# A change to a kernel

A Trainium2 kernel in raw Bass. Each change is traced through the code before it is run; then its result is given, and at the end why.

## The inputs

From the reference program:

~~~python
D_MODEL = 1024
BATCH = 1
SEQ = 512
DEPTH = 1
HEAD_DIM = 64
RWKV_HEADS = 16
RWKV_DIM = RWKV_HEADS * HEAD_DIM
DECAY_LORA = 64
AAA_LORA = 64
GATE_LORA = 160
GN_EPS = HEAD_DIM * 1e-5
RWKV_IN = 3 * RWKV_DIM + DECAY_LORA + AAA_LORA + GATE_LORA
DIL_GROUPS = ((128, 1), (512, 4), (2048, 16))
HEADS_PER_GROUP = 4
ATTN_HEADS = 3 * HEADS_PER_GROUP
ATTN_DIM = ATTN_HEADS * HEAD_DIM
ATTN_OUT_DIM = HEADS_PER_GROUP * HEAD_DIM
IN_SPLITS = (RWKV_DIM, RWKV_DIM, RWKV_DIM, DECAY_LORA, AAA_LORA, GATE_LORA,
             ATTN_DIM, ATTN_DIM, ATTN_DIM, D_MODEL, D_MODEL)
N_IN = RWKV_IN + 3 * ATTN_DIM + 2 * D_MODEL
MEM_LEN = 256
XATTN_HEADS = 4
XATTN_HEAD_DIM = D_MODEL // XATTN_HEADS
FFN_DIM = 4 * D_MODEL
NORM_EPS = 1e-6
DEPTH_2 = 2
F_WIDTH = D_MODEL
F_GROUP_DIM = 128
F_GROUPS = F_WIDTH // F_GROUP_DIM
RET_HEADS = 4
RET_DK = D_MODEL // RET_HEADS
RET_DV = D_MODEL // RET_HEADS
RET_QK = RET_HEADS * RET_DK
RET_V = RET_HEADS * RET_DV
CHUNK = 128
N_MOD = 6
def setup_inputs(seed=0):
    out = dict(first_inputs(seed))
    for name, value in second_inputs(seed + 1).items():
        if name != "x":
            out[name + "_2"] = value
    return out
def setup_inputs(seed=0):
    import zlib
    import numpy as np
    out = dict(_drawn_inputs(seed))
    spreads = {}
    factors = {'norm_mix_g': 3.945,
     'w2': 3.452,
     'a0': 4.133,
     'k_k': 5.35,
     'k_a': 3.173,
     'gn_w': 8.0,
     'gn_b': 8.0,
     'norm_x_g': 8.0,
     'norm_mem_g': 8.0,
     'norm_ffn_g': 3.089,
     'norm1_g_2': 7.319,
     'norm2_g_2': 6.045,
     'conv_b_2': 6.457,
     'final_g_2': 2.843}
    for name, (base, spread) in spreads.items():
        noise = np.random.default_rng([zlib.crc32(name.encode()), seed]).standard_normal(out[name].shape)
        drawn = base * np.exp(spread * noise) if base else spread * noise
        out[name] = __import__('jax').numpy.asarray(drawn.astype(out[name].dtype))
    for name, factor in factors.items():
        out[name] = (out[name] * factor).astype(out[name].dtype)
    return out
~~~

## The kernel

This version passes the check below. Parts that the changes do not touch are left out, as marked.

~~~python
from contextlib import ExitStack
import numpy as np
import concourse.bass as bass
from concourse import mybir
P = 128
F32 = mybir.dt.float32
F32R = mybir.dt.float32r
ALU = mybir.AluOpType
ACT = mybir.ActivationFunctionType
AX_X = mybir.AxisListType.X
D = 1024
S = 512
M = 256
KT = D // P
TC = S // P
CH = 64
NC = S // CH
PAIRS = 8
# ... lines 19 to 55 left out
class Plan:
# ... lines 57 to 101 left out
    def beside_attention(self, first, last):
        for t in range(self.stages[first][0], self.stages[last][1]):
# ... lines 104 to 122 left out
def make_plan():
    p = Plan()
    p.split("n_mix", "A1", 8, None)
# ... lines 126 to 130 left out
    for q in range(PAIRS):
# ... lines 132 to 151 left out
    before = "x_out"
# ... lines 153 to 156 left out
        before = f"down{c}"
# ... lines 158 to 172 left out
        before = f"ret_out{l}"
# ... lines 174 to 178 left out
    while len(p.source) % RING:
# ... lines 180 to 182 left out
def build_program(nc, plan, ap, out):
# ... lines 184 to 187 left out
        for i, (u, _, _) in enumerate(T["blocks"]):
# ... lines 189 to 198 left out
    with ctx:
# ... lines 200 to 202 left out
        def sem(name):
            if name not in sems:
                sems[name] = ctx.enter_context(nc.semaphore(name))
            return sems[name]
# ... lines 207 to 235 left out
            return a
        def prm(name, j=0, n=1):
            return params[:, PCOL[name][0] + j:PCOL[name][0] + j + n]
        def tab(name):
            return table[:, TCOL[name][0]:TCOL[name][1]]
# ... lines 241 to 246 stand in the diff
        base = free_at[0]
        free_at[0] = 0
        RAW = take(2, 520)
        LORA = take(S)
        GD = take(2, S)
# ... lines 252 to 254 left out
        SW, W, WI, WX, A_, KK, YC, BO0 = (take(S) for _ in range(8))
# ... lines 256 to 258 left out
        BX0, KX0, VX0, AX0, LAB, LAK, TX, TTX = (take(NC, P) for _ in range(8))
# ... lines 260 to 262 left out
        AZ = take(NC, 2, CH)
# ... lines 264 to 270 left out
        ARs, BXs, KXs, VXs, AXs, BOs = (AR0, AR1), (BX0, BX1), (KX0, KX1), (VX0, VX1), (AX0, AX1), (BO0, BO1)
        X0X, MCX, SX = LAK, TX, LAB
# ... lines 273 to 303 left out
        HAS_SINE = DFT[:, 896:897]
# ... lines 305 to 325 left out
        FRAW = take(2, 528)
        CONV = take(2, 2, S)
        y_scratch = nc.dram_tensor("y_scratch", (PAIRS - 1, P, S), F32).ap()
# ... lines 329 to 353 left out
        def slot_pieces(it, part):
            n = sum(sum(x) for x in SLOTS[:it]) + sum(SLOTS[it][:part])
# ... lines 356 to 359 left out
        def slot_units(it, part):
            at, end = {}, slot_pieces(it, part)[-1]
            for j, t in enumerate(NOW[0] + NOW[1]):
                for i, (u, _, _) in enumerate(tiles[t]["blocks"]):
                    at[u] = KT * j + i
            return max([min(at)] + [u + RING for u in at if at[u] <= end])
        assert sum(map(sum, SLOTS)) == KT * (len(NOW[0]) + len(NOW[1])) and sum(map(sum, SLOTS[:8])) == KT * len(NOW[0])
        def tile_done(eng, t):
            eng.wait_ge(sem("tile_done"), t + 1)
# ... lines 369 to 383 stand in the diff
        EVACS = {e: sum(1 for _, x in STEPS if x == e) for e in "av"}
        def emptied(eng, name, p):
            n = INDEX[name]
            e = STEPS[n][1]
            eng.wait_ge(sem("rw_emptied_" + e), p * EVACS[e] + sum(1 for _, x in STEPS[:n + 1] if x == e))
        def made(eng, name, p):
            eng.wait_ge(sem("rw_made"), p * len(STEPS) + INDEX[name] + 1)
        def rbank(name, p):
            return banks[5 + (p * len(STEPS) + INDEX[name]) % 3]
        SIDE = [(n, 0) for n in ("zw", "za", "ks", "kb", "bo")]
        for p in range(PAIRS + 1):
            for n in ("mn", "zw", "vs", "vb", "za", "ks", "zg", "kb", "bo"):
                q = p - 1 if n in ("mn", "vs", "vb", "zg") else p + 1
                if 0 <= q < PAIRS and (p, q) != (PAIRS, PAIRS):
# ... lines 398 to 404 left out
        def side_made(eng, name, p):
            eng.wait_ge(sem("side_made"), sum(1 for n, _ in SIDE[:SIDE_AT[name, p] + 1] if n not in ("kb", "vb")))
        def rsqrt(n):
            return stats[:, n % 2, :]
        def beside(p):
            if p + 2 < PAIRS:
                return list(range(*stages[f"rkv{p + 2}"]))
            t = stages["gate_a"][0] + 4 * (p + 2 - PAIRS)
            return list(range(t, t + 4))
# ... lines 414 to 419 left out
        def squares_before(name):
            return sum(FULL + 2 * TAIL if n in CLOSED else KT for n in NORMS[:NORMS.index(name)])
# ... lines 422 to 431 left out
            return [(t, n, spare_slots(name)), (t, n, 3)] if name != "out" else [(t, n, 0)] * 2
        def spare_slots(name):
            t0, t1 = stages[CLOSED[name]][0] + FULL, stages[CLOSED[name]][1] - 1
            return RING - 1 - tiles[t1]["blocks"][-1][0] + tiles[t0]["blocks"][0][0]
        REQUESTS = [(None, TC)]
# ... lines 437 to 443 stand in the diff
        for l in range(LAYERS):
            if l:
                REQUESTS += half_requests(f"n1_{l}")
            for hd in range(XH):
                before = f"ret_k{l}_{hd + 1}" if hd + 1 < XH else f"ret_g{l}_{hd}"
                REQUESTS += [(stages[before][1] - 1, TC)]
            REQUESTS += half_requests(f"n2_{l}")
        REQUESTS += half_requests("out")
        @block.sync
        def _(sp):
# ... lines 454 to 468 left out
            pieces = [(0, 0, 4), (0, 4, 8), (1, 0, 2), (1, 2, 4), (1, 4, 6), (1, 6, 8)]
            for h, j0, j1 in pieces:
                sp.wait_ge(sem("y_done"), KT * h + j1)
                sp.dma_start(out[:, j0:j1, half_cols(h)], H[:, j0:j1, half_cols(h)]).then_inc(sem("stored"), 16)
            sp.wait_ge(sem("stored"), 16 * len(pieces))
        @block.gpsimd
        def _(pool):
            done = [0]
            def low_weights(end):
                for u in range(done[0], min(end, n_units)):
# ... lines 479 to 487 left out
                done[0] = max(done[0], min(end, n_units))
            nc.gpsimd.memset(exponent[:], -0.5).then_inc(sem("exponent_set"), 1)
            pool.wait_ge(sem("exponent_set"), 1)
            for r, (t, cols, *ahead) in enumerate(REQUESTS):
# ... lines 492 to 500 left out
        def _(pe):
            seen = {"low": 0, "weights": 0}
            def tile(t, first_conv, n=S, only=None, half=None, norm=None):
                T = tiles[t]
                if T["previous"] is not None and not only and half != 1:
                    evacuated(pe, T["previous"])
                if norm and half == 1 and not only:
                    pe.wait_ge(sem("half_taken"), half_tile(norm, t - stages[CLOSED[norm]][0]) + 1)
                cols = slice(0, n) if half is None else half_cols(half)
                late = KT if conv[first_conv][3] == half_cols(0) and half != 0 else 0
                src = acts[T["src"]]
                dst = banks[bank_of(t)]
                for i, (u, col, k) in enumerate(T["blocks"]):
                    if only is not None and i != only:
                        continue
                    if u + 1 > seen["weights"]:
                        pe.wait_ge(sem("w_low"), u + 1)
                        seen["weights"] = u + 1
                    made = first_conv + late + k + 1
                    if made > seen["low"]:
                        pe.wait_ge(sem("low_done"), made)
                        seen["low"] = made
                    s = u % RING
                    first, last = i == 0, i == len(T["blocks"]) - 1
                    if T["rows"]:
                        w = T["width"]
                        xs = [src[:, q, k, T["token"] * P:(T["token"] + 1) * P] for q in range(2)]
                        wh, wl = w_hi[:, s, col:col + w], w_lo[:, s, col:col + w]
                        o = dst[:, 0:w]
                        nc.tensor.matmul(o, xs[0], wh, start=first, stop=False)
                        nc.tensor.matmul(o, xs[0], wl, start=False, stop=False)
                        mm = nc.tensor.matmul(o, xs[1], wh, start=False, stop=last)
                    else:
                        wh, wl = w_hi[:, s, col:col + P], w_lo[:, s, col:col + P]
                        xh, xl = src[:, 0, k, cols], src[:, 1, k, cols]
                        o = dst[:, cols]
                        nc.tensor.matmul(o, wh, xh, start=first, stop=False)
                        nc.tensor.matmul(o, wh, xl, start=False, stop=False)
                        mm = nc.tensor.matmul(o, wl, xh, start=False, stop=last)
                    if last_block[u] == (t, i) and not last and half != 0:
                        mm.then_inc(sem("unit_used"), 1)
                if last and half != 0:
                    mm.then_inc(sem("tile_done"), 1)
                elif last and norm:
                    mm.then_inc(sem("half_done"), 1)
# ... lines 546 to 641 left out
            def together(ts, split):
                for k in range(len(tiles[ts[0]]["blocks"]) if ts else 0):
                    for t in ts:
                        tile(t, splits[split][0], only=k)
# ... lines 646 to 654 left out
            def gate_tile(name, split, j, blocks=range(KT)):
                for k in blocks:
                    tile(plan.gates[name][0][j], splits[split][0], only=k)
# ... lines 658 to 663 left out
            stage("qk0", "n_mix", opened=3)
            together(range(*stages["v0"]), "n_mix")
            def slot(it, part):
                for n in slot_pieces(it, part):
                    tile((NOW[0] + NOW[1])[n // KT], splits["n_mix"][0], only=n % KT)
            def scores(it):
# ... lines 670 to 672 left out
                else:
                    pe.wait_ge(sem("low_done"), splits["n_mix"][1])
# ... lines 675 to 708 left out
            def next_blocks(i, blocks):
                for k in blocks:
                    tile(stages["rkv1"][0] + i, splits["n_mix"][0], only=k)
# ... lines 712 to 729 left out
            def start_group(name, p):
                n = p * len(STEPS) + INDEX[name] - 3
                if n >= 0:
                    emptied(pe, STEPS[n % len(STEPS)][0], n // len(STEPS))
                return rbank(name, p)
            def expanded(name, p, h, lhs, rhs, w=P):
                b = start_group(name, p)
                for i in range(4):
                    c = 4 * h + i
                    mm = nc.tensor.matmul(b[:, w * i:w * (i + 1)], lhs[:, c, :], rhs(c), start=True, stop=True)
                mm.then_inc(sem("rw_made"), 1)
# ... lines 741 to 745 left out
            def side(name, p):
# ... lines 747 to 754 left out
                elif name == "za":
                    mm = nc.tensor.matmul(b[:], LW_DA[64:128, :], LORA[64:128, :], start=True, stop=True)
                elif name == "zg":
# ... lines 758 to 760 left out
                elif name in ("ks", "vs"):
# ... lines 762 to 766 left out
                elif name in ("kb", "vb"):
                    spread(b, per=2)
                    return
                elif name == "bo":
                    pe.wait_ge(sem("rw_rk"), p + 1)
                    mm = nc.tensor.matmul(b[:], heads, RK, start=True, stop=True)
                else:
                    emptied(pe, "Y", p)
                    mm = nc.tensor.matmul(b[:], heads, YK, start=True, stop=True)
                mm.then_inc(sem("side_made"), 1)
            n_mix = splits["n_mix"][0]
# ... lines 778 to 780 left out
            next_blocks(1, range(0, 2))
            side("za", 0)
            next_blocks(1, range(2, KT))
            side("ks", 0)
            next_blocks(2, range(0, 5))
# ... lines 786 to 798 stand in the diff
                    if more:
# ... lines 800 to 813 stand in the diff
                expanded("kM0", p, 0, KX, lambda c: AR[:, c, :, :])
                pieces(2)
                pe.wait_ge(sem("rw_tt0"), 2 * p + 2)
                turned("tT1", p, 1, TTX)
                expanded("kM1", p, 1, KX, lambda c: AR[:, c, :, :])
                pieces(1)
# ... lines 820 to 834 stand in the diff
                        elif l == 2:
                            turned(f"tV{h}", p, h, VX)
                        elif l == 3:
                            turned(f"tK{h}", p, h, KX)
                        elif l == 4:
                            emptied(pe, f"tV{h}", p)
                            expanded(f"Z{h}", p, h, LAK, lambda c: VC[:, c, :], CH)
                        emptied(pe, f"P{l}{h}", p)
                        if l > 1:
                            emptied(pe, f"X{l - 1}{h}", p)
                        else:
                            emptied(pe, f"tA{h}", p)
                        expanded(f"D{l}{h}", p, h, TTX, lambda c: AX[:, c, :])
                        if l == 2 and h == 0:
                            side("vb", p - 1)
                    if l == 1:
                        side("vs", p - 1)
                        pieces(1)
                    elif l == 2:
                        pieces(2)
                    elif l == 3:
                        ahead_side("ks")
# ... lines 857 to 873 stand in the diff
                    emptied(pe, f"TAX{h}", p)
                    expanded(f"RM{h}", p, h, AX, lambda c: RM[:, c, :, :])
                for h in range(2):
                    emptied(pe, f"tK{h}", p)
                    b = start_group(f"N{h}", p)
# ... lines 879 to 884 left out
                ahead_side("bo")
                b = start_group("scan", p)
                emptied(pe, "N1", p)
                for c in range(1, NC - 1):
# ... lines 889 to 891 left out
                    pieces(2 if c in (1, 2, 4) else 1)
                b = start_group("Y", p)
                pe.wait_ge(sem("rw_sx"), 2 * p + 1)
                for c in range(NC):
                    if c == NC // 2:
                        pe.wait_ge(sem("rw_sx"), 2 * p + 2)
                    o = b[:, CH * c:CH * (c + 1)]
                    nc.tensor.matmul(o, X0X[:, c, :], RM[:, c, 0, :], start=True, stop=False)
                    mm = nc.tensor.matmul(o, VX[:, c, :], MRK[:, c, :], start=False, stop=(c == 0))
# ... lines 901 to 907 stand in the diff
            tile(t0 + 1, splits["y_attn"][0])
            side("vs", PAIRS - 1)
            tile(t0 + 2, splits["y_attn"][0])
            tile(t0 + 3, splits["y_attn"][0])
            side("vb", PAIRS - 1)
            side("zg", PAIRS - 1)
            for t in range(t0 + 4, t1):
                tile(t, splits["y_attn"][0])
            stage("gate_r", "n_mix")
            stage("rwkv_out", "y_rwkv")
            for i, t in enumerate(range(*stages["mix_out"])):
                for k in range(KT):
                    if i == 4 and k == 4:
                        sum_last("mem", M)
                    tile(t, splits["merged"][0], only=k)
# ... lines 923 to 935 left out
            def x_out_blocks(j, blocks):
                for k in blocks:
                    tile(x_out + j, splits["x_o"][0], only=k)
# ... lines 939 to 985 left out
            for c, _ in enumerate(chunks_of(FF1)):
                for name, split in ((f"up{c}", "n_ffn"), (f"down{c}", f"hidden{c}")):
# ... lines 988 to 997 left out
                    elif name == f"down{c}":
# ... lines 999 to 1008 left out
            for l in range(LAYERS):
# ... lines 1010 to 1051 left out
                for j in range(2, KT):
                    if j == 2:
                        for k in range(KT // 2):
                            tile(t0 + 3, splits[f"n1_{l}"][0], only=k)
# ... lines 1056 to 1135 left out
        def _(act):
# ... lines 1137 to 1143 left out
            def follow(t):
                T = tiles[t]
                again = T["rows"] and tiles[t + 1]["blocks"][0][0] == T["blocks"][0][0]
                last = min(max(u for u, _, _ in T["blocks"]) + (0 if again else 2), n_units - 1)
                if t == len(tiles) - 1:
                    last = n_units - 1
# ... lines 1150 to 1158 left out
            def take_tile(t, dst, n=S, func=ACT.Copy, scale=1.0, b0=0):
# ... lines 1160 to 1162 left out
                nc.scalar.activation(dst, banks[bank_of(t)][:, 0:n], func, scale=scale).then_inc(
# ... lines 1164 to 1190 left out
            def scaled_square(j, s, cols):
                if s >= 2:
                    act.wait_ge(sem("scaled_sq_used"), s - 1)
                nc.scalar.activation(scaled_squares[:, s % 2, cols], H[:, j, cols], ACT.Square,
                                     scale=prm("g_final", j)).then_inc(sem("scaled_sq_ready"), 1)
# ... lines 1196 to 1223 left out
            def high_halves(split, norm, following, shifts=None):
                for i, q in enumerate(range(*splits[split])):
# ... lines 1226 to 1228 left out
                    high(q, None if shifts is None else shifts[:, i % KT:i % KT + 1])
# ... lines 1230 to 1244 left out
            highs("n_mix")
            def take_operand(t):
# ... lines 1247 to 1250 left out
                else:
                    take_tile(t, QK[:, 6 * half + j, :], scale=0.125 if j < 3 else 1.0)
# ... lines 1253 to 1282 left out
            for it in range(4 * TC):
# ... lines 1284 to 1289 left out
                done(nc.scalar.activation(SC[:, it % 2, 0:nb * P], SC[:, it % 2, 0:nb * P], ACT.Exp,
                                          bias=att_stat[:, it % 2, 0:1], scale=1.0,
# ... lines 1292 to 1301 left out
            def raw(p, i):
                to_raw(stages[f"rkv{p}"][0] + i, 3 + 3 * p + i)
            def half_tanh(name, p, dst, bias):
                side_made(act, name, p)
                nc.scalar.activation(dst, banks[4][:], ACT.Tanh, bias=half_bias[:, bias + p:bias + p + 1],
                                     scale=0.5).then_inc(sem("side_emptied"), 1)
# ... lines 1308 to 1310 left out
            def decays(p):
                act.wait_ge(sem("rw_cs"), p + 1)
                nc.scalar.activation(W, CS, ACT.Exp, scale=LOG_DECAY)
                nc.scalar.activation(WI, CS, ACT.Exp, scale=-LOG_DECAY)
                done(nc.scalar.activation(WX, WX, ACT.Exp, scale=LOG_DECAY), "rw_w")
# ... lines 1316 to 1321 left out
            def spread_a(p):
                act.wait_ge(sem("rw_a"), p + 1)
                for h in range(2):
                    r = slice(64 * h, 64 * h + 64)
                    ins = nc.scalar.copy(AXs[p % 2][r, :, 64 * h:64 * h + 64], ARs[p % 2][r, :, 0, :])
# ... lines 1327 to 1336 left out
            for p in range(PAIRS):
                BX, KX, VX = BXs[p % 2], KXs[p % 2], VXs[p % 2]
                more = p + 1 < PAIRS
                if not more:
                    for j, t in enumerate(beside(p - 1)):
                        take_tile(t, GATES[:, j, :], func=ACT.Sigmoid)
                if more:
                    side_made(act, "za", p)
                    act.dma_start(LW_DA, ap["lora_w"][p + 1, :, 0, :]).then_inc(sem("lw_landed"), 16)
                def halves(name, h, wide, compact):
                    made(act, name, p)
                    src = rbank(name, p)[:].rearrange("p (c s) -> p c s", s=P)
                    cs = slice(4 * h, 4 * h + 4)
                    if wide is not None:
                        ins = nc.scalar.activation(wide[:, cs, :], src, ACT.Copy)
                    if compact is not None:
                        for i in range(2):
                            r = slice(64 * i, 64 * i + 64)
                            ins = nc.scalar.activation(compact[r, cs, :], src[r, :, 64 * i:64 * i + 64], ACT.Copy)
                    ins.then_inc(sem("rw_emptied_a"), 1)
                for h in range(2):
                    halves(f"tA{h}", h, None, AZ[:, :, 0, :])
                for h in range(2):
                    halves(f"tT{h}", h, TX, None)
                if p:
# ... lines 1362 to 1375 stand in the diff
                            halves(f"tK{h}", h, KX, None)
                        elif l == 4:
                            made(act, f"Z{h}", p)
                            nc.scalar.activation(AZ[:, 4 * h:4 * h + 4, 1, :],
                                                 rbank(f"Z{h}", p)[:, 0:256].rearrange("p (c s) -> p c s", s=CH),
                                                 ACT.Copy).then_inc(sem("rw_emptied_a"), 1)
                    if l == 2:
                        if more:
                            raw(p + 1, 2)
                            key_squares(p + 1)
                        follow(nxt.pop(0))
                    elif l in (3, 4) and nxt:
                        follow(nxt.pop(0))
                    for h in range(2):
                        halves(f"X{l}{h}", h, TTX, None)
                    if more and l == 2:
                        half_tanh("za", p + 1, A_, 8)
                    if more and l == 3:
                        spread_values(p + 1)
                        decays(p + 1)
                    if p and l == 4:
# ... lines 1397 to 1402 stand in the diff
                    follow(nxt.pop(0))
                made(act, "Y", p)
                nc.scalar.activation(YK, rbank("Y", p)[:], ACT.Copy).then_inc(sem("rw_emptied_a"), 1)
            for j, t in enumerate(beside(PAIRS - 1)):
                take_tile(t, GATES[:, 4 + j, :], func=ACT.Sigmoid)
            act.wait_ge(sem("y_stored0"), 16 * PAIRS // 2)
            act.wait_ge(sem("y_stored1"), 16 * (PAIRS // 2 - 1))
            act.dma_start(YB[:, 0:PAIRS - 1, :], y_scratch.rearrange("j p t -> p j t")).then_inc(sem("ld_y"), 16)
            act.dma_start(MEM, ap["mem"]).then_inc(sem("ld_mem"), 16)
            act.wait_ge(sem("rw_yc"), PAIRS)
# ... lines 1413 to 1453 left out
            def take_memory(t):
                T = tiles[t]
# ... lines 1456 to 1464 left out
            def x_query(j):
                take_tile(stages["x_q"][0] + j, XQ[:, j, :], scale=1.0 / 16)
            x_query(0)
            x_query(1)
            for hd in range(XH):
                for c in range(TC):
                    act.wait_ge(sem("x_max"), TC * hd + c - c % 2 + 2)
                    done(nc.scalar.activation(XP[:, c, :], banks[4 + c // 2][:, M * (c % 2):M * (c % 2 + 1)], ACT.Exp,
                                              bias=x_stat[:, c, 0:1], scale=1.0, accum_out=x_stat[:, c, 1:2]), "x_scored")
# ... lines 1474 to 1511 left out
            for l in range(LAYERS):
# ... lines 1513 to 1518 left out
                for j in range(KT + 2):
# ... lines 1520 to 1531 left out
                    if j >= 3 and j % 2:
# ... lines 1533 to 1537 left out
                        done(nc.scalar.activation(SINES[:, 1:256], banks[6 + p % 2][:, HALF_WAVES:512], ACT.Copy,
                                                  scale=HAS_SINE), "f_sines")
# ... lines 1540 to 1633 left out
        def _(dve):
            counts = {}
            V_ = nc.vector
            def do(ins, signal="vector_step", value=None):
                if value is None:
                    value = counts[signal] = counts.get(signal, 0) + 1
                ins.then_inc(sem(signal), 1)
                dve.wait_ge(sem(signal), value)
# ... lines 1642 to 1791 left out
            def shift(t, i, mu, dst):
                evacuated(dve, t)
                raw = RAW[:, i % 2, :]
                do(V_.tensor_tensor(DIFF, raw[:, 7:7 + S], raw[:, 8:8 + S], ALU.subtract))
                do(V_.scalar_tensor_tensor(dst, DIFF, prm("mu", mu), raw[:, 8:8 + S], ALU.mult, ALU.add), "shift_done")
            def shifts(p, which):
                for i in which:
                    shift(stages[f"rkv{p}"][0] + i, 3 + 3 * p + i, 8 * i + p, (R, K, V)[i])
            def shift_slot(it):
                for t in slot_tiles(it, 0) + slot_tiles(it, 1):
# ... lines 1802 to 1804 left out
                    elif i >= 3:
                        shifts(0, (i - 3,))
# ... lines 1807 to 1815 left out
            for it in range(4 * TC):
# ... lines 1817 to 1824 left out
                for g in range(3):
                    w = (min(c + 1, 2) if g == 0 else c + 1) * P
                    d_end = (256, 768, 1280)[g]
                    do(V_.scalar_tensor_tensor(SC[:, it % 2, at:at + w], DIST[:, d_end - w:d_end],
                                               -float(2.0 ** (-8.0 * (4 * g + hh + 1) / AH)), banks[4 + g][:, 0:w],
                                               ALU.mult, ALU.add), "att_scored" if g == 2 else "vector_step")
# ... lines 1831 to 1846 left out
            def four(a):
                return a[:].rearrange("p (c s) -> p c s", s=P)
# ... lines 1849 to 1860 left out
            def decay_sums(p):
                side_made(dve, "zw", p)
                dve.wait_ge(sem("side_emptied"), SIDE_AT["zw", p] + 1)
                do(V_.tensor_scalar(SW, SW, 0.5, 0.5, ALU.mult, ALU.add))
                do(V_.tensor_tensor_scan(CS, reset, SW, 0.0, ALU.mult, ALU.add))
# ... lines 1866 to 1873 left out
            def rates(p):
                dve.wait_ge(sem("side_emptied"), SIDE_AT["za", p] + 1)
                do(V_.tensor_scalar(A_, A_, 0.5, 0.5, ALU.mult, ALU.add))
                do(V_.tensor_scalar(SW, A_, -1.0, prm("k_a", p), ALU.add, ALU.mult))
                do(V_.scalar_tensor_tensor(K, SW, 1.0, K, ALU.add, ALU.mult))
                do(V_.scalar_tensor_tensor(RK, R, prm("r_k", p), K, ALU.mult, ALU.mult), "rw_rk")
            def unit_keys(p):
                spread_out()
                side_emptied(V_.tensor_tensor(KK, KK, banks[4][:], ALU.mult), "kb", p)
# ... lines 1883 to 1886 left out
            def operands(p):
# ... lines 1888 to 1890 left out
                do(V_.tensor_tensor(ARs[p % 2][:, :, 1, :], by_chunk(R), by_chunk(W), ALU.mult), "rw_ar")
# ... lines 1892 to 1895 left out
                do(V_.tensor_copy(w_ends[:, p % 2, :], by_chunk(W)[:, :, CH - 1]))
# ... lines 1897 to 1899 left out
            def centre(p):
                side_made(dve, "mn", p)
                side_emptied(V_.scalar_tensor_tensor(YC, banks[4][:], -1.0 / CH, YK, ALU.mult, ALU.add), "mn", p)
# ... lines 1903 to 1907 left out
            def normalise(p, dst=YC):
                spread_out()
                side_emptied(V_.tensor_tensor(YC, YC, banks[4][:], ALU.mult), "vb", p)
                do(V_.tensor_scalar(YC, YC, prm("gn_w", p), prm("gn_b", p), ALU.mult, ALU.add))
                do(V_.tensor_tensor(dst, YC, BOs[p % 2], ALU.add))
            def finish(p, src=YC):
# ... lines 1914 to 1917 left out
                do(V_.memset(spare, 0.0), "y_out" if p + 1 < PAIRS else "tmp_ready")
# ... lines 1919 to 1929 left out
            for p in range(PAIRS):
                AR, AX = ARs[p % 2], AXs[p % 2]
                more = p + 1 < PAIRS
                def masked(name, cs, wide, narrow):
                    src = four(rbank(name, p))
                    made(dve, name, p)
                    do(V_.tensor_tensor(both(wide[:, cs, :]), twice(src[:, :, 0:CH]), mask2(strict), ALU.mult))
                    do(V_.tensor_tensor(narrow[:, cs, :], src[:, :, CH:P], mask1(incl), ALU.mult), "rw_emptied_v")
                for h in range(2):
                    masked(f"bM{h}", slice(4 * h, 4 * h + 4), LAB, RM[:, :, 0, :])
                for h in range(2):
                    cs = slice(4 * h, 4 * h + 4)
                    do(V_.tensor_tensor(both(TTX[:, cs, :]), both(LAB[:, cs, :]), twice(mask1(level[:, 0, :])), ALU.mult))
                    do(V_.tensor_tensor(TTX[:, cs, :], TTX[:, cs, :], ident.unsqueeze(1).to_broadcast([P, 4, P]),
                                        ALU.add), "rw_tt0")
                if p:
                    centre(p - 1)
                for h in range(2):
                    masked(f"kM{h}", slice(4 * h, 4 * h + 4), LAK, MRK)
                def products(l):
                    for h in range(2):
                        cs = slice(4 * h, 4 * h + 4)
# ... lines 1952 to 1959 stand in the diff
                        cs = slice(4 * h, 4 * h + 4)
                        made(dve, f"D{l}{h}", p)
# ... lines 1962 to 1969 stand in the diff
                            shifts(p + 1, (1,))
                            keys(p + 1)
                    if l == 2 and p:
                        normalise(p - 1)
                    if more and l == 2:
                        shifts(p + 1, (2,))
                    if more and l == 3:
                        decay_sums(p + 1)
# ... lines 1978 to 1985 stand in the diff
                    src = four(rbank(f"TAX{h}", p))
                    do(V_.tensor_tensor(both(AX[:, cs, :]), twice(src[:, :, 0:CH]), mask2(heads), ALU.mult))
                    do(V_.tensor_copy(X0C[:, cs, :], src[:, :, CH:P]), "rw_emptied_v")
                for h in range(2):
                    cs = slice(4 * h, 4 * h + 4)
                    made(dve, f"RM{h}", p)
                    src = four(rbank(f"RM{h}", p))
                    do(V_.tensor_tensor(both(MCX[:, cs, :]), twice(src[:, :, CH:P]), mask2(heads), ALU.mult))
                    do(V_.tensor_tensor(AR[:, cs, 1, :], AR[:, cs, 1, :], src[:, :, 0:CH], ALU.add), "rw_emptied_v")
                    do(V_.tensor_tensor(MCX[:, cs, :], MCX[:, cs, :], ident.unsqueeze(1).to_broadcast([P, 4, P]),
                                        ALU.add))
                w_end = w_ends[:, p % 2, :]
                for h in range(2):
                    cs = slice(4 * h, 4 * h + 4)
                    made(dve, f"N{h}", p)
                    do(V_.tensor_tensor(NP_[:, cs, :], rbank(f"N{h}", p)[:, 0:256].rearrange("p (c s) -> p c s", s=CH),
                                        w_end[:, cs].unsqueeze(2).to_broadcast([P, 4, CH]), ALU.mult), "rw_emptied_v")
# ... lines 2003 to 2006 left out
                for c in range(1, NC - 1):
                    last = c == NC - 2
                    if c in (1, 2):
                        expand(X0X, X0C, c - 1)
                    elif c == 4:
                        expand(SX, SC_, 0, "rw_sx")
                    if last:
                        made(dve, "scan", p)
                    else:
                        dve.wait_ge(sem("rw_stepped"), p * (NC - 3) + c)
                    do(V_.scalar_tensor_tensor(SC_[:, c + 1, :], rbank("scan", p)[:, CH * c:CH * (c + 1)],
                                               w_end[:, c:c + 1], NP_[:, c, :], ALU.mult, ALU.add),
                       "rw_emptied_v" if last else "rw_state")
                expand(SX, SC_, 1, "rw_sx")
                if more:
# ... lines 2022 to 2029 left out
            centre(PAIRS - 1)
            norm_statistic(PAIRS - 1)
            attention_out(0, 4)
            normalise(PAIRS - 1, YSQ)
            attention_out(4, KT)
            dve.wait_ge(sem("ld_y"), 16)
            for j in range(PAIRS):
                if j < PAIRS - 1:
                    do(V_.tensor_copy(tmp[:, (q + j) % 2, :], YB[:, j, :]), "tmp_ready")
                else:
                    finish(PAIRS - 1, YSQ)
                if j:
                    low(q + j - 1)
            low(q + PAIRS - 1)
# ... lines 2044 to 2046 left out
            def gated_pairs(name, first, j0=0, j1=KT):
                for j in range(j0, j1):
# ... lines 2049 to 2054 left out
                    else:
                        do(V_.tensor_tensor(MERGED[:, j, :], MERGED[:, j, :], g, ALU.add), "gate_used")
                        do(V_.memset(spare, 0.0), "tmp_ready")
            q = splits["merged"][0]
            for j, t in enumerate(range(*stages["rwkv_out"])):
                evacuated(dve, stages["gate_r"][0] + j)
                take_tile(t, lambda b: V_.tensor_tensor(GATES[:, j, :], GATES[:, j, :], b[:], ALU.mult))
                do(V_.tensor_tensor(tmp[:, (q + j) % 2, :], MERGED[:, j, :], GATES[:, j, :], ALU.add), "tmp_ready")
# ... lines 2063 to 2102 left out
            def modulate(i):
                i -= ADA_LATE
                for u in (ada_units(i) if 0 <= i < ADA_SPAN else ()):
# ... lines 2106 to 2112 left out
                    else:
                        do(V_.scalar_tensor_tensor(o, w, c_act[:, k:k + 1], o, ALU.mult, ALU.add), "ada_used")
            for c, _ in enumerate(chunks_of(FF1)):
# ... lines 2116 to 2122 left out
                def behind(j):
                    modulate(16 * c + 8 + j)
                    if 16 * c + 8 + j == ADA_SPAN + ADA_LATE + 2:
                        dve.wait_ge(sem("ada_summed"), ADA_BLOCKS)
                        for l in range(LAYERS):
                            do(V_.tensor_tensor(mods[:, ADA * l:ADA * (l + 1)], banks[6][:, ADA * l:ADA * (l + 1)],
                                                prm(f"ada_b{l}", 0, ADA), ALU.add))
                            for i in range(2):
                                do(V_.scalar_tensor_tensor(scaled[:, 16 * l + 8 * i:16 * l + 8 * i + 8],
                                                           mods[:, ADA * l + 24 * i + 8:ADA * l + 24 * i + 16], 1.0,
                                                           prm(f"norm{i + 1}_{l}", 0, 8), ALU.add, ALU.mult))
# ... lines 2134 to 2140 left out
            for l in range(LAYERS):
# ... lines 2142 to 2231 left out
                for c, (a, n_hidden) in enumerate(chunks_of(FF2)):
                    t0 = stages[f"ff_in{l}_{c}"][0]
                    def gated(j, d):
                        i = FF2 * l + a + j
                        for half in range(2):
                            evacuated(dve, t0 + 2 * j + half)
                            raw, o, col = FRAW[:, half, :], CONV[:, i % 2, half, :], FF2 * half + a + j
# ... lines 2239 to 2375 left out
~~~

## The check

Each version is built for the chip and then run in the instruction-level simulator with its race detector on. The run must end, and the outputs must be finite and agree with the reference within bounds. A version can fail by a data race, a semaphore race, a deadlock, NaN or inf, wrong values, a read of memory that it has not written, or a refusal by the build. The simulator fills memory that was never written with NaN and refuses most reads of bytes that still belong to an earlier tile.

## Change 1, to the kernel above

~~~diff
--- before.py
+++ after.py
@@ -241,6 +241,7 @@
         ident, ones, heads, strict, incl, ident_c, reset, quads = (
             tab(n) for n in ("ident", "ones", "heads", "strict", "incl", "ident_c", "reset", "quads"))
         level = tab("level").rearrange("p (l s) -> p l s", s=CH)
+        upper_rows, lower_rows = incl[:, CH // 2 - 1:CH // 2], level[:, 5, 0:1]
         H = take(KT, S)
         MERGED = take(KT, S)
         gate_buf = take(2, S)
@@ -369,15 +370,15 @@
         STEPS = [("bM0", "v"), ("bM1", "v"), ("tA0", "a"), ("tA1", "a"), ("tT0", "a"), ("kM0", "v"), ("tT1", "a"),
                  ("kM1", "v"), ("P10", "v"), ("P11", "v")]
         BETWEEN = {1: "tB", 2: "tV", 3: "tK", 4: "Z"}
-        for l in range(1, 6):
+        for l in range(1, 5):
             for h in range(2):
-                if l in BETWEEN:
-                    STEPS += [(f"{BETWEEN[l]}{h}", "a")]
+                STEPS += [(f"{BETWEEN[l]}{h}", "a")]
                 STEPS += [(f"D{l}{h}", "v")]
             for h in range(2):
                 STEPS += [(f"X{l}{h}", "a")]
-                if l < 5:
+                if l < 4:
                     STEPS += [(f"P{l + 1}{h}", "v")]
+        STEPS += [("U0", "a"), ("U1", "a"), ("W0", "v"), ("W1", "v")]
         STEPS += [(f"{w}{h}", "v") for w in ("TAX", "RM", "N") for h in range(2)]
         STEPS += [("scan", "v"), ("Y", "a")]
         INDEX = {name: n for n, (name, _) in enumerate(STEPS)}
@@ -437,7 +438,7 @@
         REQUESTS += [(stages["rkv0"][1] - 1, 2 * TC, 3)]
         for p in range(PAIRS):
             last = stages[f"rkv{p + 1}"][1] - 1 if p + 1 < PAIRS else stages["gate_a"][0] + 3
-            REQUESTS += [(last, 2 * TC)] * ((p > 0) + (p + 1 < PAIRS))
+            REQUESTS += [(last, 2 * TC)] * (p > 0) + [(last, 2 * TC, 3)] * (p + 1 < PAIRS)
         REQUESTS += [(stages["gate_a"][1] - 1, 2 * TC)]
         REQUESTS += [(stages["mix_out"][0] + 4, M // P), (stages["mem_k"][0] + 4, TC)] + half_requests("ffn")
         REQUESTS += half_requests("final")
@@ -786,13 +787,16 @@
             side("kb", 0)
             next_blocks(2, range(5, KT))
             side("bo", 0)
+            filler = [t for p in range(PAIRS) for t in beside(p)]
+            piece = [0]
+            def pieces_until(end):
+                while piece[0] < min(end, KT * len(filler)):
+                    tile(filler[piece[0] // KT], n_mix, only=piece[0] % KT)
+                    piece[0] += 1
             for p in range(PAIRS):
-                piece = [0]
+                due = KT * sum(len(beside(q)) for q in range(p + 1))
                 def pieces(n):
-                    for _ in range(n):
-                        if piece[0] < KT * len(beside(p)):
-                            tile(beside(p)[piece[0] // KT], n_mix, only=piece[0] % KT)
-                            piece[0] += 1
+                    pieces_until(min(piece[0] + n, due + KT))
                 AR, BX, KX, VX, AX = (a[p % 2] for a in (ARs, BXs, KXs, VXs, AXs))
                 more = p + 1 < PAIRS
                 def ahead_side(name):
@@ -800,14 +804,18 @@
                         side(name, p + 1)
                     else:
                         pieces(1)
+                if p == 0:
+                    pieces(2)
                 pe.wait_ge(sem("rw_ar"), p + 1)
                 for h in range(2):
                     expanded(f"bM{h}", p, h, BX, lambda c: AR[:, c, :, :])
+                if p == 0:
+                    pieces(3)
                 pe.wait_ge(sem("rw_ax"), p + 1)
                 for h in range(2):
                     turned(f"tA{h}", p, h, AX)
                 side("mn", p - 1)
-                pieces(1)
+                pieces(3)
                 pe.wait_ge(sem("rw_tt0"), 2 * p + 1)
                 turned("tT0", p, 0, TTX)
                 pe.wait_ge(sem("rw_kx"), p + 1)
@@ -820,15 +828,13 @@
                 for h in range(2):
                     emptied(pe, f"tT{h}", p)
                     expanded(f"P1{h}", p, h, LAB, lambda c: TX[:, c, :])
-                for l in range(1, 6):
+                for l in range(1, 5):
                     if l == 1:
                         ahead_side("zw")
                     elif l == 3:
                         ahead_side("za")
                     elif l == 4:
                         side("zg", p - 1)
-                    elif l == 5:
-                        ahead_side("kb")
                     for h in range(2):
                         if l == 1:
                             turned(f"tB{h}", p, h, BX)
@@ -857,17 +863,23 @@
                         pieces(1)
                     elif l == 4:
                         pieces(2)
-                    elif l == 5:
-                        pieces(1)
                     for h in range(2):
                         emptied(pe, f"D{l}{h}", p)
                         turned(f"X{l}{h}", p, h, TX)
-                        if l < 5:
+                        if l < 4:
                             expanded(f"P{l + 1}{h}", p, h, LAB, lambda c: TX[:, c, :])
+                ahead_side("kb")
+                for h in range(2):
+                    emptied(pe, f"X4{h}", p)
+                    emptied(pe, f"Z{h}", p)
+                    expanded(f"U{h}", p, h, TTX, lambda c: AZ[:, c, :, :])
                 pieces(1)
                 for h in range(2):
-                    emptied(pe, f"X5{h}", p)
-                    emptied(pe, f"Z{h}", p)
+                    emptied(pe, f"U{h}", p)
+                    expanded(f"W{h}", p, h, LAB, lambda c: AX[:, c, :])
+                pieces(1)
+                for h in range(2):
+                    emptied(pe, f"W{h}", p)
                     expanded(f"TAX{h}", p, h, TTX, lambda c: AZ[:, c, :, :])
                 pieces(1)
                 for h in range(2):
@@ -901,7 +913,7 @@
                     if c:
                         mm = nc.tensor.matmul(o, SX[:, c, :], AR[:, c, 1, :], start=False, stop=True)
                 mm.then_inc(sem("rw_made"), 1)
-                pieces(4 * KT)
+                pieces_until(due)
             t0, t1 = stages["attn_out"]
             side("mn", PAIRS - 1)
             tile(t0, splits["y_attn"][0])
@@ -1362,14 +1374,15 @@
                     act.wait_ge(sem("rw_yc"), p)
                     done(nc.scalar.activation(YSQ, YC, ACT.Square), "rw_ysq")
                 if more:
+                    raw(p + 1, 0)
                     half_tanh("zw", p + 1, SW, 0)
                 nxt = beside(p)
-                for l in range(1, 6):
+                for l in range(1, 5):
                     for h in range(2):
                         if l == 1:
                             halves(f"tB{h}", h, BX, RM[:, :, 1, :])
-                            if more:
-                                raw(p + 1, h)
+                            if more and h:
+                                raw(p + 1, 1)
                         elif l == 2:
                             halves(f"tV{h}", h, VX, VC)
                         elif l == 3:
@@ -1397,6 +1410,11 @@
                         act.wait_ge(sem("y_out"), p)
                         act.dma_start(y_scratch[p - 1], YO[:, (p - 1) % 2, :]).then_inc(sem(f"y_stored{(p - 1) % 2}"), 16)
                         act.dma_start(LW_G, ap["lora_w"][p, :, 1:3, :]).then_inc(sem("lw_g_landed"), 16)
+                for h in range(2):
+                    made(act, f"U{h}", p)
+                    nc.scalar.activation(AXs[p % 2][:, 4 * h:4 * h + 4, :],
+                                         rbank(f"U{h}", p)[:].rearrange("p (c s) -> p c s", s=P), ACT.Copy,
+                                         scale=upper_rows).then_inc(sem("rw_emptied_a"), 1)
                 if more:
                     spread_a(p + 1)
                 while nxt:
@@ -1952,8 +1970,10 @@
                         made(dve, f"P{l}{h}", p)
                         do(V_.tensor_tensor(both(AX[:, cs, :]), both(four(rbank(f"P{l}{h}", p))),
                                             twice(mask1(level[:, l, :])), ALU.mult), "rw_emptied_v")
-                for l in range(1, 6):
+                for l in range(1, 5):
                     products(l)
+                    if l == 1 and more:
+                        shifts(p + 1, (0,))
                     if l == 4 and p:
                         finish(p - 1)
                     for h in range(2):
@@ -1962,8 +1982,6 @@
                         do(V_.tensor_tensor(TX[:, cs, :], TX[:, cs, :], four(rbank(f"D{l}{h}", p)), ALU.add),
                            "rw_emptied_v")
                     if l == 1:
-                        if more:
-                            shifts(p + 1, (0,))
                         if p:
                             norm_statistic(p - 1)
                         if more:
@@ -1978,8 +1996,12 @@
                         key_statistic(p + 1)
                     if more and l == 4:
                         rates(p + 1)
-                    if more and l == 5:
                         unit_keys(p + 1)
+                for h in range(2):
+                    made(dve, f"W{h}", p)
+                    az = AZ[:, 4 * h:4 * h + 4, :, :].rearrange("p c i s -> p c (i s)")
+                    do(V_.scalar_tensor_tensor(az, four(rbank(f"W{h}", p)), lower_rows, az, ALU.mult, ALU.add),
+                       "rw_emptied_v")
                 for h in range(2):
                     cs = slice(4 * h, 4 * h + 4)
                     made(dve, f"TAX{h}", p)
~~~

### Trace

1. The hunks in order.
   - Tables: `upper_rows` is column 31 of `incl` and `lower_rows` is `level[:, 5, 0:1]`, both [P,1] SBUF scalars.
   - `STEPS`: level 5 goes (`D5*`, `X5*`, `P5*`). `U0 U1` (ACT) and `W0 W1` (DVE) come in. This renumbers `INDEX` and the banks 5..7.
   - `REQUESTS`: the per-pair key request gains a third field, 3.
   - PE: `piece` becomes one counter over all pairs, and `pieces(n)` may run to `due + KT`. Pair 0 gains `pieces(2)` and `pieces(3)`, and the call after `side("mn", p - 1)` grows from 1 to 3.
   - PE: the level loop ends at 4. `kb`, then `U` from TTX and AZ, then `W` from LAB and AX, precede `TAX`. The pair ends with `pieces_until(due)`.
   - ACT: `raw(p + 1, 0)` moves from `tB0` to just before `half_tanh("zw", ...)`. `raw(p + 1, 1)` stays at `tB1`. U is copied to AX with `scale=upper_rows`.
   - DVE: `shifts(p + 1, (0,))` moves between `products(1)` and the D1 adds, `unit_keys` moves to l == 4, and W is added into AZ.

2. Is the new algebra right? `expanded` gives lhs.T @ rhs. TTX holds the transpose of T, whose 32-row diagonal blocks are complete after level 4, so U = T·AZ. Scaling by s <= 31 keeps x1 = T11·b1. LAB.T @ AX gives L·x1, and `lower_rows` adds L21·x1 to b2. TAX = T·AZ then gives x1 and T22(b2 + L21·x1).
   `incl` multiplies `src[:, :, CH:P]` with source rows on partitions, so its column 31 is 1 for rows 0..31 of each head if it is the inclusive triangle its name and use indicate. `level[:, l, :]` multiplies P, whose rows are destinations, so column 0 of level 5 marks rows 32..63. The table contents are not printed, but the old level 5 product used the same plane in that orientation. The algebra closes.

3. Are the operands legal? The U copy is ACT, PSUM to SBUF, with a [P,1] scale. The Trainium skill's ScalarE page allows a per-partition pointer there. The W instruction has one PSUM tensor, one SBUF tensor and a [P,1] scalar, and the PSUM page allows one tensor input from PSUM. `AZ[:, 4h:4h+4, :, :]` has contiguous i and s, so the merge to 128 columns is valid. All operands start at partition 0.

4. Are the AX and AZ accesses ordered?
   - U overwrites AX, last read by D4. PE waits for `X4{h}`, whose transposes follow the wait for `D4{h}` emptied.
   - ACT's copy follows `made("U")`, later in PE order than D4. `W{h}` waits for `U{h}` emptied.
   - DVE writes AZ after W is made. U, which read AZ, precedes W in PE order. TAX waits for `W{h}` emptied.
   - DVE rewrites AX after TAX is made, past W's read. This closes.

5. `STEPS` against issue order: after level 4 PE issues X40, X41, U0, U1, W0, W1, TAX0, TAX1, which matches the list. `P{l+1}` is pushed for l < 4 in both lists. The `start_group` wait on n - 3 therefore refers to groups already issued.

6. Which PSUM banks can the fillers use? The `side` groups are read from `banks[4]`. `rbank` returns `banks[5 + ... % 3]`, so 5, 6 and 7. That leaves banks 0..3 for weight tiles during the pair loop. An rkv tile covers S = 512 fp32 columns, a whole 2 KiB bank.

7. What occupies those banks when pair 0 starts? PE has run `next_blocks` for rkv1 up to `next_blocks(2, range(5,KT))`: the three tiles rkv1[0], [1] and [2]. They are evacuated by `raw(1, i)`. ACT calls it as `raw(p + 1, 0)`, `raw(p + 1, 1)` and `raw(p + 1, 2)` inside its pair loop at p = 0. Three banks are full, and one is left for rkv2[0].

8. Filler count in pair 0. `filler` begins with `beside(0)` = rkv2[0], [1], [2], and `due` = 24, so the cap of 32 is not reached.
   - `pieces(2)` before `rw_ar`: pieces 0, 1.
   - `pieces(3)` after bM1: pieces 2, 3, 4.
   - `pieces(3)` after `side("mn", -1)`: pieces 5, 6, 7. rkv2[0] is complete and all four banks hold unevacuated or newly made tiles.
   - PE then waits for `rw_tt0`, issues `tT0`, waits for `rw_kx` and issues `kM0`.
   - `pieces(2)`: piece 8 is `tile(filler[1], n_mix, only=0)`.

9. Does piece 8 wait? In `tile`, `not only` is true for only = 0, so `evacuated(pe, T["previous"])` runs. `bank_of` and `previous` are left out. By step 6 the tile must reuse one of banks 0..3, and at this point they hold rkv1[0..2] and rkv2[0]. The earliest to be freed is rkv1[0], by `raw(1, 0)`. Reusing any of the other three would wait even longer.

10. Can ACT reach `raw(1, 0)` by then? ACT's order in pair 0 is `halves("tA0")`, `halves("tA1")`, `halves("tT0")`, `halves("tT1")`, then, with p = 0 skipping YSQ, `raw(p + 1, 0)`. `halves("tT1")` starts with `made(act, "tT1", p)`, which waits for `rw_made` >= INDEX + 1 = 7. PE's groups so far are bM0, bM1, tA0, tA1, tT0 and kM0: six increments. The seventh comes from `turned("tT1", p, 1, TTX)`, which stands after `pieces(2)` and the `rw_tt0` wait.

11. The cycle: PE at piece 8 waits for an evacuation of an rkv1 tile; ACT must pass `made("tT1")` before making it; PE must pass piece 8 before issuing tT1. Could the DVE free the bank? Its `shift` itself calls `evacuated(dve, t)` and reads RAW, so it waits for the same ACT copy. Could ACT's left-out setup lines have emptied rkv1[0] already? The printed loop still performs `raw(1, 0)` as its one evacuation, and a second copy of the tile would upset the count. The question does not close.

12. Was this position safe before? The old code ran `pieces(1)` and then `pieces(2)` ahead of tT1, so pieces 0..2 only. All were inside rkv2[0], the free fourth bank. Piece 8 came only after level 2, well past `raw(1, 0)` at tB0. The added 2 + 3 + 2 pieces move the boundary across tT1.

13. Remaining places. The third field 3 lets the pool prepare further units; lines 492 to 500, which define it, are left out. The RAW slot of `raw(p + 1, 0)` is rewritten after shift (p, 1), if the left-out `to_raw` waits on that as its callers need. `shifts(p + 1, (0,))` before D1 waits for ACT's `raw`, which needs only tT1 and earlier groups, so it adds no cycle. A positive carry into later pairs could repeat step 9, but pair 0 comes first.

14. Weighing: the arithmetic, operands and AX/AZ ordering hold. The fault is the PE/ACT wait cycle in pair 0, at filler block 8 before tT1. It does not depend on timing, since both queues are in program order. The remaining doubt is the left-out bank map, limited by the count of eight banks. The forecast is a deadlock.

Verdict before the run: it deadlocks (chance of passing: 10 in 100).

### Result

The version deadlocked.

~~~text
DeadlockException: Deadlock detected!
simulate(): machine quiescent with 8 timeline(s) still parked — deadlock:
  Core 0: PE waits for ACT, ACT waits for PE.
  Core 0: PE is stuck at I-5354 (EventSemaphore, just before kernel.py:538): bank_free3 (Sem128) is 18 and must be >= 19. ACT I-22440 (Activation, kernel.py:1175) would add 1, but comes 2 instructions after I-22437, where ACT is stuck; 118 more instructions would add to it.
  Core 0: ACT is stuck at I-22437 (Activation, kernel.py:1363): rw_made (Sem144) is 6 and must be >= 7. PE I-5366 (Matmult, kernel.py:745) would add 1, but comes 11 instructions after I-5354, where PE is stuck; 409 more instructions would add to it.
  Core 0: DVE is stuck at I-26864 (TensorTensor, kernel.py:1954): rw_made (Sem144) is 6 and must be >= 8. PE I-5366 (Matmult, kernel.py:745) would add 1, but comes 11 instructions after I-5354, where PE is stuck; 409 more instructions would add to it.
  Core 0: SP is stuck at I-120 (DMACopy, kernel.py:469): w_low (Sem105) is 31 and must be >= 32. PL I-1390 (TensorTensor, kernel.py:486) would add 1, but comes 4 instructions after I-1386, where PL is stuck; 440 more instructions would add to it.
  Core 0: PL is stuck at I-1386 (EventSemaphore, just before kernel.py:486): w_high (Sem115) is 31 and must be >= 32. ACT I-22473 (TensorCopy, kernel.py:1169) would add 1, but comes 24 instructions after I-22437, where ACT is stuck; 440 more instructions would add to it.
~~~

## Trying a fix

Steps 8 to 11 found this. PE's missing `bank_free3` 19 is the release before filler block 8; ACT would add it in `raw(1, 0)`, but waits in `halves("tT1")` with `rw_made` at 6 of 7. PE adds the seventh only in `turned("tT1")`.

~~~diff
--- before.py
+++ after.py
@@ -796,6 +796,7 @@
             for p in range(PAIRS):
                 due = KT * sum(len(beside(q)) for q in range(p + 1))
+                limit = [due - KT * len(beside(p)) + KT]
                 def pieces(n):
-                    pieces_until(min(piece[0] + n, due + KT))
+                    pieces_until(min(piece[0] + n, limit[0]))
                 AR, BX, KX, VX, AX = (a[p % 2] for a in (ARs, BXs, KXs, VXs, AXs))
                 more = p + 1 < PAIRS
@@ -856,4 +857,5 @@
                     if l == 1:
                         side("vs", p - 1)
+                        limit[0] = due + KT
                         pieces(1)
                     elif l == 2:
~~~

Each pair stops after its first filler tile until `vs` is issued, past tT1 and D1. Otherwise 29 printed pieces in pair 0 would carry five into pair 1 and repeat the cycle. With the limit the printed calls reach 26, a carry of two, and pair 6 stays below block 32, whose bank is freed only in pair 7. Left-out weight waits and the shifted RAW order remain risks, so passing is likely but not certain. Chance of passing: 80 in 100.

The patched version passed the check.

The pass confirms that the wait cycle is gone and that the version meets the bounds; the patched version was not run on a chip. The limit cures the fault. It holds filler back in pair 0: the calls through the one just after kM1 ask for eleven blocks and get eight, and the other three run later. From pair 1 on, the printed counts do not pass the limit, so it takes nothing from them. No run tested the carry on its own, and the forecast of 26 rests on the printed calls.

## Why change 1 failed

An engine's waits stand in its program order, so a wait on PE must not depend on a group that PE issues later. The printed streams decide the case. Before the change only three filler blocks came ahead of tT1, all inside one tile whose bank was already free, so the late `raw` was harmless. A chip running these waits would hang too (not run), as the Trainium skill's page on debugging hangs says of unsatisfiable semaphore waits.

The trace in hindsight. Steps 8 to 11 decided it, with step 12 giving the contrast.

Step 9 inferred the bank reuse, since `bank_of` and `previous` are left out; the message confirms it. Step 11 guessed about ACT's left-out setup lines, and the message settles that the release is still ahead on ACT. Step 2 took the table contents on their use, and step 13 assumed the waits in `to_raw`. The failing run did not settle either, but the patched version keeps both the algebra and the RAW slots and passes. Step 13 also saw that a carry could repeat the fault in later pairs. By the printed calls, pairs 1 to 5 each ask for 24 blocks, which is what each is due, so the carry stays as pair 0 leaves it.

To carry over. When filler matmuls are moved earlier on PE, find each block that now comes before the point where its PSUM bank used to be free, in later iterations too. Then check that the engine freeing that bank does not first wait, directly or through another engine, for a group that PE issues after that block.
